# A change to a kernel

A Trainium2 kernel in Tile. Each change is traced through the code before it is run; then its result is given, and at the end why.

## The inputs

From the reference program:

~~~python
D_MODEL = 1024
BATCH = 1
SEQ = 256
DEPTH = 2
GRID_W = 64
CTX_LEN = 256
HEAD_DIM = 64
NA_HEADS = 4
WIN_H = 8
WIN_W = 16
GQA_Q_HEADS = 8
GQA_KV_HEADS = 2
GQA_GROUP = GQA_Q_HEADS // GQA_KV_HEADS
MLA_HEADS = 4
MLA_Q_RANK = 256
MLA_KV_RANK = 128
MLA_NOPE_DIM = 64
MLA_ROPE_DIM = 32
MLA_V_DIM = 64
ROPE_THETA = 10000.0
Q_BLOCK = 128
N_BRANCHES = 3
FFN_DIM = 2816
N_EXPERTS = 8
TOP_K = 2
EXPERT_DIM = 2816
EXPERT_ROW_BLOCK = 256
NORM_EPS = 1e-6
N_DENSE = (DEPTH + 1) // 2
N_MOE = DEPTH // 2
NA_WIDTH = NA_HEADS * HEAD_DIM
GQA_WIDTH = GQA_Q_HEADS * HEAD_DIM
MLA_WIDTH = MLA_HEADS * MLA_V_DIM
KV_SIZES = (NA_WIDTH, NA_WIDTH, GQA_KV_HEADS * HEAD_DIM, GQA_KV_HEADS * HEAD_DIM, MLA_KV_RANK, MLA_ROPE_DIM)
Q_SIZES = (NA_WIDTH, GQA_WIDTH, MLA_Q_RANK)
KV_WIDTH = sum(KV_SIZES)
Q_WIDTH = sum(Q_SIZES)
GATE_WIDTH = N_BRANCHES * D_MODEL
IN_WIDTH = KV_WIDTH + Q_WIDTH + GATE_WIDTH
NA_SCALE = HEAD_DIM ** -0.5
GQA_SCALE = HEAD_DIM ** -0.5
~~~

The reference program's inputs, by name, type and shape:

~~~text
x: float32 [1, 256, 1024]
c: float32 [1, 1024]
ctx: float32 [1, 256, 1024]
c_ctx: float32 [1024]
w_ada: float32 [2, 1024, 6144]
b_ada: float32 [2, 6144]
norm_mix: float32 [2, 1024]
norm_ffn: float32 [2, 1024]
w_in: float32 [2, 1024, 5024]
q_norm_gqa: float32 [2, 64]
k_norm_gqa: float32 [2, 64]
q_lora_norm: float32 [2, 256]
kv_lora_norm: float32 [2, 128]
w_uq: float32 [2, 256, 384]
w_ukv: float32 [2, 128, 512]
rpb: float32 [2, 4, 15, 31]
w_o_na: float32 [2, 256, 1024]
w_o_gqa: float32 [2, 512, 1024]
w_o_mla: float32 [2, 256, 1024]
w_out: float32 [2, 1024, 1024]
w_ffn_gu: float32 [1, 1024, 5632]
w_ffn_dn: float32 [1, 2816, 1024]
w_router: float32 [1, 1024, 8]
w_moe_gu: float32 [1, 8, 1024, 5632]
w_moe_dn: float32 [1, 8, 2816, 1024]
norm_final: float32 [1024]
~~~

## The kernel

This version passes the check below. Parts that the changes do not touch are left out, as marked.

~~~python
from contextlib import ExitStack, contextmanager
import numpy as np
import concourse.bass as bass
import concourse.tile as tile
from concourse import mybir
from concourse.bass import ds
FT = mybir.dt.float32
F16 = mybir.dt.float16
I32 = mybir.dt.int32
AF = mybir.ActivationFunctionType
OP = mybir.AluOpType
AX = mybir.AxisListType
PSUM = bass.MemoryType.PSUM
D = 1024
KD = 8
NTOK = 512
NLAT = 256
FF = 2816
NF = 22
NE = 8
CAP = 96
VW = 416
WS = 2.0 ** 10
AS = 2.0 ** 3
PSC = 2.0 ** 10
US = 1.0 / (WS * AS)
EPS = 1e-6
MASKED = -1e30
MAGIC = float(0x5F1FFFF9)
NEWTON, NEWTON_A = 0.703952253, 2.38924456
CST_W = {}
def _blocks(w):
    k, n = w.shape
    return w.reshape(k // 128, 128, n).transpose(1, 0, 2)
def _chunk_tile(w, col_lists):
    return np.concatenate([_blocks(w[:, c]).reshape(128, -1) for c in col_lists], axis=1)
def _perm():
    return [np.concatenate([np.arange(64) + 64 * c, np.arange(64) + 64 * (4 + c)]) for c in range(4)]
# ... lines 39 to 79 left out
ORDER_IN = ["ckv_kg", "kna", "qna", "v0", "v1", "cq", "qg0", "qg1", "g0_0", "g0_1", "g0_2", "g0_3", "up", "wo0"]
def tile_width(name):
    if name in ("v0", "v1"):
        return 4 * VW
    if name == "up":
        return 1536
    if name.startswith("gw"):
        return 1536 if name[2] == "1" else 1280
    if name.startswith("dn"):
        return 1408
    return 2048
def stream_names(i):
    n = list(ORDER_IN) + [f"gw{b}_{d}" for b in (1, 2) for d in range(8)]
    n += [f"wout{j}" for j in range(4)]
    if i == 0:
        n += [f"gu{f}" for f in range(NF)] + [f"dn{d}_{s}" for d in range(8) for s in range(2)]
    return n
def offsets(names):
    o, off = {}, 0
    for n in names:
        o[n] = off
        off += 128 * tile_width(n)
    return o, off
def rope_tables():
    rows = (np.arange(NLAT) // 64).astype(np.float32)
    cols = (np.arange(NLAT) % 64).astype(np.float32)
    def ang(half):
        n = half // 2
        inv = np.power(np.float32(10000.0), -np.arange(n, dtype=np.float32) / np.float32(n)).astype(np.float32)
        return np.concatenate([rows[:, None] * inv, cols[:, None] * inv], axis=-1).T.astype(np.float32)
    a = ang(32)
    cosg = np.tile(np.cos(a), (4, 1)).astype(np.float32)
    sing = np.tile(np.sin(a), (4, 1)).astype(np.float32)
# ... lines 113 to 121 left out
def const_mats():
# ... lines 123 to 132 left out
    tri = np.tile((np.arange(8)[None, :] < np.arange(8)[:, None]).astype(np.float32).reshape(1, 64), (128, 1))
    slot = np.tile(np.arange(128, dtype=np.float32)[None], (128, 1))
# ... lines 135 to 138 left out
CM = {}
# ... lines 140 to 143 left out
CM_W = _o
CV = {}
# ... lines 146 to 150 left out
CV_W = _o
def vectors(c, c_ctx, b_ada, norm_mix, norm_ffn, norm_final, q_norm, k_norm, q_lora, kv_lora):
    col = lambda v: v.reshape(-1, 128).T
    parts = [np.stack([col(c[0]), col(c_ctx)], axis=2).reshape(128, 16)]
    parts += [col(b_ada[0]), col(b_ada[1]), col(norm_mix[0]), col(norm_mix[1]), col(norm_ffn[0]), col(norm_ffn[1]),
              col(norm_final)]
    for v in (q_norm, k_norm):
        for i in range(2):
            parts.append(np.concatenate([v[i], v[i]])[:, None])
    parts += [col(q_lora[0]), col(q_lora[1]), col(kv_lora[0]), col(kv_lora[1])]
    return np.concatenate(parts, axis=1)
def na_bias(rpb):
    q = np.arange(NLAT)
    r, j = q // 64, q % 64
    col0 = np.clip(j - 8, 0, 48)
    dr = r[None, :] - r[:, None] + 7
    dc = np.clip(j[None, :] - j[:, None], -15, 15) + 15
    inside = (j[None, :] >= col0[:, None]) & (j[None, :] < col0[:, None] + 16)
    b = np.where(inside[None, None], rpb[:, :, dr, dc], np.float32(MASKED))
    return np.ascontiguousarray(b.reshape(2, 4, 2, 128, 256).transpose(3, 0, 2, 1, 4))
def moe_tiles(w_gu, w_dn, w_router):
    g = w_gu.reshape(NE, KD, 128, 2, NF, 128)
    g = g.transpose(0, 4, 2, 3, 1, 5).reshape(NE, NF, 128, 2048)
    d = w_dn.reshape(NE, 22, 128, 2, 512).transpose(0, 3, 1, 2, 4).reshape(NE, 11, 4, 128, 512)
    d = d.transpose(0, 1, 3, 2, 4).reshape(NE, 11, 128, 2048)
    return np.concatenate([g, d], axis=1).reshape(-1), np.ascontiguousarray(_blocks(w_router)).reshape(128, 64)
# ... lines 177 to 198 left out
def trunk(tc, A, out):
    nc = tc.nc
    V, S, T, G = nc.vector, nc.scalar, nc.tensor, nc.gpsimd
    cnt = [0]
    def nm(p="t"):
        cnt[0] += 1
        return f"{p}{cnt[0]}"
    def mul(o, a, b):
        V.tensor_tensor(o, a, b, op=OP.mult)
    def add(o, a, b):
        V.tensor_tensor(o, a, b, op=OP.add)
    def stt(o, a, s, b, op0=OP.mult, op1=OP.mult, **kw):
        return V.scalar_tensor_tensor(o, a, s, b, op0=op0, op1=op1, **kw)
    def split(hi, lo, src, scale):
        h = S.activation(hi, src, AF.Copy, scale=scale)
        return h, stt(lo, src, scale, hi, OP.mult, OP.subtract)
    p0 = tc.alloc_tile_pool(name="p0", bufs=1)
    st = tc.alloc_tile_pool(name="st", bufs=1)
    pp = tc.alloc_tile_pool(name="pp", bufs=1, space=PSUM)
    def psum(tag, bufs):
        return lambda shape=(128, 512), dt=FT: pp.tile(list(shape), dt, tag=tag, bufs=bufs, name=nm("p" + tag))
    pa, pg, pb = psum("a", 4), psum("g", 2), psum("b", 2)
    def dram(name, off, w):
        src = A[name]
        return bass.AP(tensor=src.tensor, offset=src.offset + off, ap=[[w, 128], [1, w]])
    RAW, WB = 4, 3
# ... lines 225 to 227 left out
    issued = [None]
    def take(kind, slots):
        order = [g for g in slots for _ in range(g[2])]
        g = order[turn[kind] % len(order)]
        turn[kind] += 1
        return g
    def new_raw():
        pool, tag, n = take("raw", raw_slots)
        return pool.tile([128, 2048], FT, tag=tag, bufs=n, name=nm("raw"))
    def load_raw(name, off, w=2048):
        raw = new_raw()
        nc.sync.dma_start(raw[:, :w], dram(name, off, w))
        return raw
    def load_w(name, off, w=2048):
        return split_w(load_raw(name, off, w), w)
    def new_parts():
        pool, tag, n = take("wb", wb_slots)
        return [pool.tile([128, 2048], F16, tag=tag + h, bufs=n, name=nm("w" + h)) for h in "hl"]
    @contextmanager
    def behind(*instructions):
        with ExitStack() as stack:
            for i in instructions:
                stack.enter_context(tc.issue_after(i.ins))
            yield
    def split_w(raw, w, parts=None, step=1024):
        if parts is None:
            parts = new_parts()
        hi, lo = parts
        for a in range(0, w, step):
            b = min(w, a + step)
            issued[0] = split(hi[:, a:b], lo[:, a:b], raw[:, a:b], WS)
        return hi, lo
    def prod(ps, sh, sl, mh, ml, first, last):
        T.matmul(ps, sh, mh, start=first, stop=False)
        T.matmul(ps, sh, ml, start=False, stop=False)
        T.matmul(ps, sl, mh, start=False, stop=last)
    def mm3(ps, terms):
        n = len(terms)
        for i, t in enumerate(terms):
            prod(ps, *t, i == 0, i == n - 1)
    vec = p0.tile([128, CV_W], FT, name="vec")
    nc.scalar.dma_start(vec, A["vec"])
    cmat = p0.tile([128, CM_W], FT, name="cmat")
    nc.scalar.dma_start(cmat, A["cmat"])
    xT = p0.tile([128, KD, NTOK], FT, name="xT")
    for k in range(0, KD, 2):
        nc.sync.dma_start(xT[:, k:k + 2, :].rearrange("p a b -> p (a b)"), A["xt"][:, k * 512:(k + 2) * 512])
    ropet = p0.tile([128, 7 * 128], FT, name="ropet")
    rope = ropet[:, :768].rearrange("p (a b) -> p a b", a=3)
    rope_n = ropet[:, 768:].rearrange("p (t c) -> p t c", t=2)
    def cv(n):
        o, w = CV[n]
        return vec[:, o:o + w]
    def cm(n):
        o, w = CM[n]
        return cmat[:, o:o + w]
# ... lines 284 to 286 left out
    ident16 = p0.tile([128, 128], F16, name="ident16")
    V.tensor_copy(ident16, ident)
    cs = p0.tile([128, 8, 2], FT, name="cs")
    cst = p0.tile([128, 16], FT, name="cst")
# ... lines 291 to 294 left out
    c32 = p0.tile([128, 8, 32], FT, name="c32")
    G.memset(c32, 0.0)
    V.tensor_copy(c32[:, :, 0:2], cs)
    mod = [p0.tile([128, 48, 2], FT, name=f"mod{i}") for i in range(2)]
    am = p0.tile([128, 2, 2, 8, 2], FT, name="am")
    sm = p0.tile([128, 2, 2, 8, 2], FT, name="sm")
    rs_n = p0.tile([128, 3, 4], FT, name="rs_n")
    bscale = p0.tile([128, 128], FT, name="bscale")
    V.tensor_scalar(bscale, ident, 8.0 * AS * AS, None, op0=OP.mult)
    def late_consts():
        nc.sync.dma_start(ropet, A["rope"])
    def ada_tile(pool, cb, t):
        raw = load_raw("ada1", t * 128 * 2048)
        for j in range(2):
            ch = 2 * t + j
            for s in range(2):
                if s == 1 and ch >= 16:
                    continue
                scr = pool.tile([128, D], F16, tag="scr", bufs=1, name=nm("scr"))
                stt(scr, raw[:, j * D:(j + 1) * D], 0.5, cb[:, s, :], OP.mult, OP.mult,
                    accum_out=mod[1][:, ch, s:s + 1])
# ... lines 316 to 322 left out
        half, what = divmod(g, 3)
# ... lines 324 to 332 left out
    def ada0_sums(c):
        ps = pg()
        for s in range(2):
            w = load_raw("ada0", (2 * c + s) * 128 * 2048)
            for k in range(4):
                T.matmul(ps[32 * k:32 * k + 32], c32[:, 4 * s + k, :], w[:, 512 * k:512 * k + 512],
                         start=(s == 0), stop=(s == 1))
        row = st.tile([128, 512], FT, tag="sq", bufs=3, name=nm("row"))
        S.copy(row, ps)
        return row
    def ada0_cols(row, ch):
        pm = pb([128, 4, 2])
        for k in range(4):
            T.matmul(pm[:, k], row[:, 128 * k:128 * k + 128], cm("pick"), start=True, stop=True)
        m = mod[0][:, ch:ch + 4, :]
        add(m, pm, cv("b0")[:, ch:ch + 4, None].to_broadcast([128, 4, 2]))
        return m
    def first_mod(half):
        d = slice(4 * half, 4 * half + 4)
        rows = [ada0_sums(2 * half + j) for j in range(2)]
        m = ada0_cols(rows[0], 8 + 4 * half)
        u = am[:, 0, 0, d]
        V.tensor_scalar(u, m, 1.0, AS, op0=OP.add, op1=OP.mult)
        mul(u, u, cv("nm0")[:, d, None].to_broadcast([128, 4, 2]))
        m = ada0_cols(rows[1], 4 * half)
        V.tensor_scalar(sm[:, 0, 0, d], m, AS, None, op0=OP.mult)
    def ada0_jobs():
        q = []
        for c in range(4, 12):
            q.append(lambda c=c: ada0_cols(ada0_sums(c), 4 * c))
            if c % 2:
                q.append(lambda g=c // 2: ada_group(0, g))
        return q
    def ada1_jobs(pool):
        cb = pool.tile([128, 2, D], FT, name="cb")
        cbf = cb.rearrange("p a b -> p (a b)")
        def prep():
            nc.sync.dma_start(cbf, bass.AP(tensor=A["cc"].tensor, offset=A["cc"].offset, ap=[[0, 128], [1, 2 * D]]))
            t = new_raw()
            S.activation(t, cbf, AF.Tanh, scale=0.5)
            stt(cbf, t, 1.0, cbf, OP.add, OP.mult)
# ... lines 374 to 379 left out
    def rsqrt(y, v, t):
        V.tensor_scalar(t.bitcast(I32), v.bitcast(I32), 1, None, op0=OP.logical_shift_right)
        V.tensor_scalar(y.bitcast(I32), t.bitcast(I32), -1.0, MAGIC, op0=OP.mult, op1=OP.add)
        mul(t, y, y)
        stt(t, t, -0.375 * NEWTON, v, OP.mult, OP.mult)
        stt(y, t, 0.375 * NEWTON * NEWTON_A, y, OP.add, OP.mult)
        mul(t, y, y)
        stt(v, t, 64.0 / 9.0, v, OP.mult, OP.mult)
        stt(t, v, -10.0 / 3.0, v, OP.add, OP.mult)
        stt(y, t, 5.0, y, OP.add, OP.mult)
    class Norm:
        def __init__(self, i, half, parts):
            self.i, self.half, self.parts = i, half, parts
            self.o = 128 * parts[0][0]
            self.n = 128 * (parts[-1][1] - parts[0][0])
            self.acc, self.lastsq, self.pr = {}, {}, {}
            self.late = 0
        def square(self, p, k):
            t0, t1 = self.parts[p]
            n = 128 * (t1 - t0)
            if k == 0:
                self.acc[p] = st.tile([128, n], FT, tag="acc", bufs=2, name=nm("acc"))
                S.activation(self.acc[p], xT[:, 0, 128 * t0:128 * t1], AF.Square)
                return
            sq = st.tile([128, 512], FT, tag="sq", bufs=3, name=nm("sq"))[:, :n]
            S.activation(sq, xT[:, k, 128 * t0:128 * t1], AF.Square)
            if self.late and k > self.late:
                self.partial(p, sq, False, k == KD - 1)
                return
            if k < KD - 1:
                add(self.acc[p], self.acc[p], sq)
            else:
                self.lastsq[p] = sq
            if self.late and k == self.late:
                self.ps = [pg([128, 1]), pa([128, 1])]
                self.partial(p, self.acc[p], True, False)
        def stats(self, p):
            self.sums(p)
            self.spread(p)
        def partial(self, p, x, first, last):
            t0, t1 = self.parts[p]
            for t in range(t0, t1):
                c = slice(128 * (t - t0), 128 * (t - t0) + 128)
                T.matmul(self.ps[t - t0], x[:, c], e_one, start=first, stop=last)
# ... lines 424 to 437 left out
        def spread(self, p):
            t0, t1 = self.parts[p]
            pr = pb()
            for t in range(t0, t1):
                T.transpose(pr[:, (t - t0) * 128:(t - t0 + 1) * 128], rs_n[:, 1, t:t + 1].to_broadcast([128, 128]), ident)
            self.pr[p] = pr[:, :128 * (t1 - t0)]
        def alloc(self):
            self.hh = st.tile([128, KD, self.n], F16, name=nm("hh"), tag="hh", bufs=1)
            self.hl = st.tile([128, KD, self.n], F16, name=nm("hl"), tag="hl", bufs=1)
        def apply(self, p, ks=range(KD)):
            t0, t1 = self.parts[p]
            i, half = self.i, self.half
            for k in ks:
                u = st.tile([128, 512], FT, tag="sq", bufs=3, name=nm("hu"))
                for s in range(2):
# ... lines 453 to 459 left out
                    stt(self.hl[:, k, h], uu, sm[:, i, half, k, s:s + 1], self.hh[:, k, h], OP.add, OP.subtract)
    def group(nrm, jobs, ks=range(KD)):
        for k in ks:
            for ps, w, j, c in jobs:
                o = j * 1024 + k * 128
                c = slice(c.start - nrm.o, c.stop - nrm.o)
                prod(ps, w[0][:, o:o + 128], w[1][:, o:o + 128], nrm.hh[:, k, c], nrm.hl[:, k, c],
                     k == 0, k == KD - 1)
    CTX, LAT, ALL = slice(0, 256), slice(256, 512), slice(0, NTOK)
    def token_slice(nrm, p):
        t0, t1 = nrm.parts[p]
        return slice(128 * t0, 128 * t1)
    def residual(ps, d, c, gate, o=0):
        for s in range(2):
            a, b = max(c.start, 256 * (1 - s)), min(c.stop, 256 * (2 - s))
            if a < b:
                stt(xT[:, d, a:b], ps[:, a - o:b - o], gate(s), xT[:, d, a:b], OP.mult, OP.add)
    def start(pool, nrm):
        raw_slots.append((pool, "raw2", 8))
        offs, _ = offsets(stream_names(0))
# ... lines 480 to 489 left out
        jobs = [(p4[0], wa, 0, ALL), (p4[1], wa, 1, ALL), (p4[2], wb, 0, ALL), (p4[3], wb, 1, ALL)]
# ... lines 491 to 496 left out
    def mixer(pool, i, ada_q, nrm, nxt, first=None):
        last = i == 1
# ... lines 499 to 501 left out
        offs, _ = offsets(stream_names(i))
        NF_ = 8 if last else 8
        def ada(n):
            for _ in range(n):
                if ada_q:
                    ada_q.pop(0)()
        def W(name, n=0):
            r = load_w(f"ws{i}", offs[name], tile_width(name))
            ada(n)
            return r
        def ft(name="f"):
            return pool.tile([128, NTOK], FT, tag="f", bufs=NF_, name=nm(name))
        def hl_tile(p, n, name, full=False):
            tag, b = ("h", 36) if not last else (("h", 13) if full else ("hq", 24))
            w = NTOK if full else nq
            return (pool.tile([p, w], F16, tag=tag, bufs=b, name=nm(name)),
                    pool.tile([p, w], F16, tag=tag, bufs=b, name=nm(name)))
        def proj(w, j, c):
            ps = pg()[:, :c.stop - c.start]
            group(nrm, [(ps, w, j, c)])
            return ps
        def up_proj(ps, w, offs_, mov):
            mm3(ps, [(w[0][:, o:o + 128], w[1][:, o:o + 128], m[0], m[1]) for o, m in zip(offs_, mov)])
        macc = pool.tile([128, KD, nq], FT, name=nm("macc"), tag="macc")
# ... lines 526 to 538 left out
        t_q = range(2 if last else 0, 4)
        def keep(ps, c):
            r, q = ft("rq"), ft("sqq")
            S.activation(q[:, c], ps, AF.Square, scale=US)
            V.tensor_scalar(r[:, c], ps, US, None, op0=OP.mult)
            return r, q
        def inv_rms(tiles, sets):
            t0, nt, n = tiles[0], len(tiles), sum(x[1] for x in sets)
            ps = pb([128, nt, n])
            sv = pool.tile([128, 3, nt, n], FT, tag="sv", bufs=3, name=nm("sv"))
# ... lines 549 to 559 left out
        def bcast(rstd, tiles, s, two):
            ps = pb()
            if two:
                xp = ft("xp").rearrange("p (t a b) -> p t a b", t=4, a=2)[:, :len(tiles)]
                S.copy(xp, rstd[:, :, s:s + 2][:, :, :, None].to_broadcast([128, len(tiles), 2, 64]))
            for j, t in enumerate(tiles):
                src = xp[:, j].rearrange("p a b -> p (a b)") if two else rstd[:, j, s:s + 1].to_broadcast([128, 128])
                T.transpose(ps[:, t * 128:(t + 1) * 128], src, ident)
            return ps
        def normed(r, c, ps_r, g):
            stt(r[:, c], r[:, c], g, ps_r[:, c])
        def turned(dst, r, c):
            pr = pg()
            T.matmul(pr[:, :256], cm("rot"), r[:, LAT], start=True, stop=True)
            t2 = ft("rt")[:, :NLAT]
            mul(t2, pr[:, :256], rope[:, 1, :])
            mul(r[:, LAT], r[:, LAT], rope[:, 0, :])
            add(r[:, LAT], r[:, LAT], t2)
            split(dst[0], dst[1], r[:, c], AS)
        def rope32(dst, ps, cl, clat):
            tmp = ft("rt")[:, :NLAT]
            stt(tmp[64:96], ps[96:128, clat], US, rope[96:128, 2, :])
            stt(dst[64:96, clat], ps[64:96, clat], US, rope[64:96, 2, :])
            add(dst[64:96, clat], dst[64:96, clat], tmp[64:96])
            if cl is not None:
                S.activation(dst[64:96, cl], ps[64:96, cl], AF.Copy, scale=US)
# ... lines 586 to 595 left out
        def qna_proj(j):
            if j == 0:
                qna.append(W("qna"))
            k_ = qn2[j]
            ps = proj(qna[0], j, qs)
            split(k_[0], k_[1], ps, AS * US)
            qna.append(k_)
# ... lines 603 to 607 left out
        def head_bias(h):
            b = pool.tile([128, NTOK], FT, tag="b", bufs=4, name=nm("bias")) if last else ft("bias")
            b = b.rearrange("p (t k) -> p t k", t=2)
            src = A["bias"]
            nc.sync.dma_start(b, bass.AP(tensor=src.tensor, offset=src.offset + i * 2048 + h * 256,
                                         ap=[[4096, 128], [1024, 2], [1, 256]]))
            return b
        def load_biases(c):
            for a in range(2):
                biases[2 * c + a] = head_bias(2 * c + a)
        vh = pool.tile([128, 4, 640], F16, name=nm("vh"), tag="vh")
        vl = pool.tile([128, 4, 640], F16, name=nm("vl"), tag="vl")
        krn = pool.tile([128, 4, 32], FT, name=nm("krn"), tag="krn")
        krp = pool.tile([128, 4, 96], FT, name=nm("krp"), tag="krp")
        G.memset(krp, 0.0)
        w0, w1 = W("v0"), W("v1")
        def value(t):
            ps = pa()[:, :VW]
            ts_ = slice(t * 128, t * 128 + 128)
            terms = []
            for k in range(KD):
                ww, o = (w0, VW * k) if k < 4 else (w1, VW * (k - 4))
                terms.append((nrm.hh[:, k, ts_], nrm.hl[:, k, ts_], ww[0][:, o:o + VW], ww[1][:, o:o + VW]))
            mm3(ps, terms)
            split(vh[:, t, :384], vl[:, t, :384], ps[:, :384], AS * US)
            S.activation(krn[:, t] if t >= 2 else krp[:, t, 64:], ps[:, 384:], AF.Copy, scale=US)
# ... lines 634 to 647 left out
        def gate0(d):
            if d % 2 == 0:
                gw[0] = W(f"g0_{d // 2}")
            S.activation(macc[:, d], proj(gw[0], d % 2, qs), AF.Tanh, scale=0.5 * US)
        cnq, qg, km, qm = [], [], [], []
        class Latent:
            def __init__(self):
                self.r, self.q = [], []
            def proj(self):
                if not self.r:
                    self.w = W("cq")
                r, q = keep(proj(self.w, len(self.r), qs), qs)
                self.r.append(r)
                self.q.append(q)
            def sums(self):
                self.rstd = inv_rms(t_q, [(self.q, 1, 256)])
            def spread(self):
                ps = bcast(self.rstd, t_q, 0, 0)
                for j, r in enumerate(self.r):
                    h = hl_tile(128, nq, "cn")
                    stt(r[:, qs], r[:, qs], cv(f"ql{i}")[:, j:j + 1], ps[:, qs])
                    split(h[0], h[1], r[:, qs], AS)
                    cnq.append(h)
        class Grouped:
            def __init__(self, g):
                self.g, self.r, self.q = g, [], []
            def proj(self):
                if not self.r:
                    self.w = W(f"qg{self.g}")
                r, q = keep(proj(self.w, len(self.r), qs), qs)
                self.r.append(r)
                self.q.append(q)
            def sums(self):
                self.rstd = inv_rms(t_q, [([q], 2, 64) for q in self.q])
            def spread(self):
                for j in range(2):
                    normed(self.r[j], qs, bcast(self.rstd, t_q, 2 * j, 1), cv(f"qn{i}"))
            def turn(self):
                for r in self.r:
                    k_ = hl_tile(128, nq, "qg")
                    turned(k_, r, qs)
                    qg.append(k_)
# ... lines 690 to 705 left out
        def mla_keys(hp):
            ps = pg()
            up_proj(ps, gw[1], [1024 + 128 * hp], [cn0])
            for a in range(2):
                split(km[2 * hp + a][0][0:64], km[2 * hp + a][1][0:64], ps[64 * a:64 * a + 64], AS * US)
        def mla_query(h):
            ps = pg()
            up_proj(ps[:, :nq], gw[1], [512 * k + 128 * h for k in range(2)], cnq)
            split(qm[h][0][0:64], qm[h][1][0:64], ps[0:64, :nq], AS * US)
            r32 = ft("r32")
            rope32(r32, ps, None if last else CTX, slice(nq - 256, nq))
            split(qm[h][0][64:96], qm[h][1][64:96], r32[64:96, :nq], AS)
        def mla_values():
            for t in range(4):
                ps = pg()[:, :256]
                ts_ = slice(t * 128, t * 128 + 128)
                mm3(ps, [(cn0[0][:, ts_], cn0[1][:, ts_], gw[1][0][:, 1280:1536], gw[1][1][:, 1280:1536])])
                split(vh[:, t, 384:], vl[:, t, 384:], ps, AS * US)
# ... lines 724 to 728 left out
        def more_pairs():
            for c in range(4):
                pairs.append([(qg[c], 64 * a, kg, 64 * a, 64, 256 + 64 * a, 0.125, None) for a in range(2)] + [qg[c]])
            for c in range(2):
                pairs.append([(qm[2 * c + a], 0, km[2 * c + a], 0, 96, 384 + 128 * c + 64 * a, 96.0 ** -0.5, None)
                              for a in range(2)] + [ym[c]])
        def weights(hd, ps, lat_group):
            nk = 512 if lat_group else 256
            sc = hd[6] / (AS * AS)
            sml = pool.tile([128, 8], FT, tag="sml", bufs=6, name=nm("sml"))
            mx, nb, sums, rc = (sml[:, 2 * j:2 * j + 2] for j in range(4))
            P = [ft("P") for _ in range(2 if lat_group else 1)]
            P = [p[:] for p in P] if lat_group else [P[0][:, :256], P[0][:, 256:]]
# ... lines 742 to 751 left out
            pt = pool.tile([128, 2, 8, 128], F16, tag="pt", bufs=3, name=nm("pt"))
            for t in range(2):
                pn = pool.tile([128, 2, nk], F16, tag="pn", bufs=3, name=nm("pn"))
# ... lines 755 to 789 left out
        def merge0(d):
            if d == 0:
                gw[2] = W("wo0")
            ps = pg()[:, :nq]
            up_proj(ps, gw[2], [256 * d, 256 * d + 128], [p[2] for p in pairs[:2]])
            stt(macc[:, d], macc[:, d], 1.0, ps, OP.add, OP.mult)
# ... lines 796 to 812 left out
        def weave(us, dense):
            n, done = len(us), 0
            for u in range(n + 1):
# ... lines 816 to 820 left out
                jobs = [f for group_ in dense[done:upto] for f in group_]
                for j, f in enumerate(jobs):
                    if u and j == len(jobs) // 2:
                        values(*us[u - 1])
                    f()
                if u and not jobs:
                    values(*us[u - 1])
                done = upto
        f = lambda fn, *a: lambda: fn(*a)
        cq, g0, g1 = Latent(), Grouped(0), Grouped(1)
        prep = [[cq.proj, cq.proj],
# ... lines 832 to 834 left out
                [mla_prep, f(gate0, 2)]]
        if not last:
            load_biases(0)
        weave(units(0, 2), prep)
# ... lines 839 to 848 left out
        def out_proj(ps, w, a, c):
            c = slice(c.start - q0, c.stop - q0)
            up_proj(ps, w, [a * 1024 + k * 128 for k in range(KD)], [(mh[k][:, c], ml[k][:, c]) for k in range(KD)])
        halves = [token_slice(nxt, p) for p in range(len(nxt.parts))]
        def out_chunk(w, d, c):
            ps = (pa if d % 2 else pg)()[:, :c.stop - c.start]
            out_proj(ps, w, d % 2, c)
            residual(ps, d, c, lambda s: mod[i][:, 16 + d, s:s + 1], c.start)
            for p, h in enumerate(halves):
                if c in (qs, h):
                    nxt.square(p, d)
        for j in range(2):
            w = W(f"wout{j}")
            for a in range(2):
                out_chunk(w, 2 * j + a, qs)
        w = [W("wout2"), W("wout3")]
        if last:
            presplit.append(split_w(load_raw("wm", 0), 2048, step=2048))
        for p, c in enumerate(halves):
            for d in range(4, 8):
                out_chunk(w[d // 2 - 2], d, c)
                if last and p == 1 and d > 4:
                    (nxt.spread, lambda q: (nxt.alloc(), nxt.apply(q, range(4))), lambda q: None)[d - 5](0)
            if p == 0:
                (nxt.sums if last else nxt.stats)(0)
        while ada_q:
            ada_q.pop(0)()
    def ffn(pool, ada_q, nrm, nxt):
        offs, _ = offsets(stream_names(0))
        def W(name):
            r = load_w("ws0", offs[name], tile_width(name))
            if ada_q and name not in ("gu0", "gu1", "gu2"):
                ada_q.pop(0)()
            return r
        dh = pool.tile([128, NF, NTOK], F16, name="dh")
        dl = pool.tile([128, NF, NTOK], F16, name="dl")
        def act(f, p_g, p_u):
            t = pool.tile([128, NTOK], FT, tag="ft", bufs=2, name=nm("ft"))
            S.activation(t, p_g, AF.Silu, scale=US)
            mul(t, t, p_u)
            split(dh[:, f], dl[:, f], t, US * AS)
        nrm.alloc()
        w2 = [W("gu0"), W("gu1")]
        p4 = [pa() for _ in range(4)]
        for p in range(2):
# ... lines 894 to 897 left out
            group(nrm, [(p4[2 * f + a][:, c], w2[f], a, c) for f in range(2) for a in range(2)])
        act(0, p4[0], p4[1])
        act(1, p4[2], p4[3])
        for f in range(2, NF):
            w = W(f"gu{f}")
            p_g, p_u = pa(), pa()
            group(nrm, [(p_g, w, 0, ALL)])
            group(nrm, [(p_u, w, 1, ALL)])
            act(f, p_g, p_u)
        for d in range(8):
            ws = [W(f"dn{d}_{s}") for s in range(2)]
            if d == 7:
                while ada_q:
                    ada_q.pop(0)()
            for c in ([ALL] if d < 7 else [token_slice(nxt, p) for p in range(2)]):
                ps = pg()[:, :c.stop - c.start]
                mm3(ps, [(ws[f // 11][0][:, 128 * (f % 11):128 * (f % 11) + 128],
                          ws[f // 11][1][:, 128 * (f % 11):128 * (f % 11) + 128], dh[:, f, c], dl[:, f, c])
                         for f in range(NF)])
                residual(ps, d, c, lambda s: mod[0][:, 40 + d, s:s + 1], c.start)
                for p in range(2):
                    if c == ALL or c == token_slice(nxt, p):
                        nxt.square(p, d)
                if d == 7 and c == CTX:
                    nxt.stats(0)
    n_m0 = Norm(0, 0, [(0, 4)])
# ... lines 924 to 926 left out
    with tc.tile_pool(name="s0", bufs=1, reuse_waits="tile") as pool:
        p4_0 = start(pool, n_m0)
    with tc.tile_pool(name="m0", bufs=1, reuse_waits="tile") as pool:
        mixer(pool, 0, ada0_jobs(), n_m0, n_f0, p4_0)
    with tc.tile_pool(name="f0", bufs=1, reuse_waits="tile") as pool:
        ffn(pool, ada1_jobs(pool), n_f0, n_m1)
    px = tc.alloc_tile_pool(name="px", bufs=1, reuse_waits="tile")
    presplit = []
    wrf = px.tile([128, 64], FT, name="wrf")
    nc.scalar.dma_start(wrf, A["wr"])
    wrh = px.tile([128, 64], F16, name="wrh")
    wrl = px.tile([128, 64], F16, name="wrl")
    split(wrh, wrl, wrf, WS)
    lower = px.tile([128, 128], F16, name="lower")
    V.tensor_copy(lower, cm("lower"))
    ones16 = px.tile([128, 128], F16, name="ones16")
    V.memset(ones16, 1.0)
    with tc.tile_pool(name="m1", bufs=1, reuse_waits="tile") as pool:
        mixer(pool, 1, [], n_m1, n_f1)
    py_ = tc.alloc_tile_pool(name="py", bufs=1, reuse_waits="tile")
    hn = [py_.tile([128, 2, D], F16, name=f"hn{j}") for j in range(2)]
    posm = py_.tile([128, 2, NE], FT, name="posm")
    wsel = py_.tile([128, 2, NE, 2], F16, name="wsel")
    cnti = px.tile([128, 1], I32, name="cnti")
    slot = cm("slot")
    def route(pool):
        nrm = n_f1
        hh, hl = nrm.hh, nrm.hl
        pl = pg([128, 2, 8])
        def logits(t):
            ts_ = slice(128 * t, 128 * t + 128)
            mm3(pl[:, t, :], [(hh[:, k, ts_], hl[:, k, ts_], wrh[:, 8 * k:8 * k + 8], wrl[:, 8 * k:8 * k + 8])
                              for k in range(KD)])
            pts = [pa([128, D], F16) for _ in range(2)]
            for pt, src in zip(pts, (hh, hl)):
                for k in range(KD):
                    T.transpose(pt[:, 128 * k:128 * k + 128], src[:, k, ts_], ident16)
            return pts
# ... lines 965 to 968 left out
        nrm.apply(1)
        with behind(nrm.end):
            for j in range(2):
                c = S.copy(hn[j][:, 0, :], pts[j])
        pts = logits(1)
        with behind(c):
            c = S.copy(hn[1][:, 1, :], pts[1])
        V.tensor_copy(hn[0][:, 1, :], pts[0])
        L = pool.tile([128, 2, 8], FT, name="L")
        V.tensor_scalar(L, pl, US, None, op0=OP.mult)
        cmpt = pool.tile([128, 2, 8, 8], FT, name="cmpt")
        eqt = pool.tile([128, 2, 8, 8], FT, name="eqt")
        tri = cm("tri").rearrange("p (a b) -> p a b", a=8)
        sh = [128, 8, 8]
        for t in range(2):
            other, own = L[:, t, None, :].to_broadcast(sh), L[:, t, :, None].to_broadcast(sh)
            V.tensor_tensor(cmpt[:, t], other, own, op=OP.is_gt)
            V.tensor_tensor(eqt[:, t], other, own, op=OP.is_equal)
            mul(eqt[:, t], eqt[:, t], tri)
        add(cmpt, cmpt, eqt)
        rank = pool.tile([128, 2, 8], FT, name="rank")
        V.tensor_reduce(rank, cmpt, axis=AX.X, op=OP.add)
        sel = pool.tile([128, 2, 8], FT, name="sel")
        V.tensor_scalar(sel, rank, 1.5, None, op0=OP.is_lt)
        sel16 = pool.tile([128, 2, 8], F16, name="sel16")
        V.tensor_copy(sel16, sel)
        pq = pb([128, 3, 8])
        T.matmul(pq[:, 0], lower, sel16[:, 0], start=True, stop=True)
        T.matmul(pq[:, 1], ones16, sel16[:, 0], start=True, stop=False)
        T.matmul(pq[:, 1], lower, sel16[:, 1], start=False, stop=True)
        T.matmul(pq[:, 2], ones16, sel16[:, 0], start=True, stop=False)
        T.matmul(pq[:, 2], ones16, sel16[:, 1], start=False, stop=True)
        stt(posm, pq[:, 0:2], 1.0, sel, OP.add, OP.mult)
        V.tensor_scalar(posm, posm, -1.0, None, op0=OP.add)
        mxc = pool.tile([128, 1], FT, name="mxc")
        V.tensor_reduce(mxc, pq[:, 2], axis=AX.X, op=OP.max)
        V.tensor_copy(cnti, mxc)
        nm1 = pool.tile([128, 2], FT, name="nm1")
        V.tensor_reduce(nm1, L, axis=AX.X, op=OP.max)
        V.tensor_scalar(nm1, nm1, -1.0, None, op0=OP.mult)
        ex = pool.tile([128, 2, 8], FT, name="ex")
        with behind(c):
            for t in range(2):
                e_ = S.activation(ex[:, t], L[:, t], AF.Exp, bias=nm1[:, t:t + 1])
        with behind(e_):
            hi0 = S.activation(presplit[1][0], ahead[0], AF.Copy, scale=WS)
        mul(ex, ex, sel)
        sx = pool.tile([128, 2], FT, name="sx")
        V.tensor_reduce(sx, ex, axis=AX.X, op=OP.add)
# ... lines 1018 to 1020 left out
        V.tensor_copy(wsel[:, :, :, 0], ex)
        with behind(V.tensor_tensor(wsel[:, :, :, 1], ex, wsel[:, :, :, 0], op=OP.subtract)):
            issued[0] = hi0, stt(presplit[1][1], ahead[0], WS, presplit[1][0], OP.mult, OP.subtract)
        def rest(last):
            with behind(last, issued[0][1]):
                idle = pool.tile([128, 1], FT, name="idle")
                S.activation(idle, nm1[:, 0:1], AF.Silu)
                hi = S.activation(presplit[2][0], ahead[1], AF.Copy, scale=WS)
                issued[0] = hi, stt(presplit[2][1], ahead[1], WS, presplit[2][0], OP.mult, OP.subtract)
        return rest
    def slot_matrices(pool, es, pos, w, slots):
        n = len(es)
        P = pool.tile([128, 2, n, CAP], F16, tag=f"P{n}", bufs=1, name=nm("P"))
        for t in range(2):
            sh = [128, n, CAP]
            V.tensor_tensor(P[:, t], slots[:, None, :CAP].to_broadcast(sh), pos(t)[:, :, None].to_broadcast(sh),
                            op=OP.is_equal)
        PT = []
        for a in range(0, n, 2):
            m = min(2, n - a)
            pt = pb([128, 2, NLAT], F16)
            for e in range(m):
                for t in range(2):
                    T.transpose(pt[:CAP, e, 128 * t:128 * t + 128], P[:, t, a + e], ident16)
            if a < 4 < n:
                t_ = st.tile([128, 512], FT, tag="acc", bufs=2, name=nm("PT")).rearrange("p (e t) -> p e t", e=2)[:CAP]
            else:
                t_ = pool.tile([CAP, m, NLAT], FT, tag=f"PT{n}_{a}", bufs=1, name=nm("PT"))
            S.copy(t_, pt[:CAP, :m])
            PT += [t_[:, e] for e in range(m)]
        pw = pb([128, n, 2])[:CAP]
        for e in range(n):
            for t in range(2):
                T.matmul(pw[:, e], P[:, t, e], w(t)[:, e, :], start=(t == 0), stop=(t == 1))
        wsl = pool.tile([CAP, n], FT, tag=f"wsl{n}", bufs=1, name=nm("wsl"))
        V.tensor_reduce(wsl, pw, axis=AX.X, op=OP.add)
        V.tensor_scalar(wsl, wsl, 1.0 / (WS * PSC), None, op0=OP.mult)
        return [(wsl[:, e:e + 1], PT[e], lambda t, e=e: P[:, t, e]) for e in range(n)]
    turned = [None]
    def gather(pool, P):
        xg = pool.tile([128, KD, 2, CAP], F16, tag="xg", bufs=2, name=nm("xg"))
        for j in range(2):
            for h in range(2):
                ps = (pb if h else pa)([128, 4, CAP])
                for k in range(4):
                    for t in range(2):
                        kk = 4 * h + k
                        T.matmul(ps[:, k], hn[j][:, t, 128 * kk:128 * kk + 128], P(t), start=(t == 0), stop=(t == 1))
                turned[0] = S.copy(xg[:, 4 * h:4 * h + 4, j], ps)
        return xg
    def expert(pool, wsl, xg, tile_of, jobs, meanwhile, last=lambda *y: None, halves=(lambda *y: None,) * 2):
        n_hl = NF
        hdh = pool.tile([128, n_hl, CAP], F16, tag="hd", bufs=2, name=nm("hdh"))
        hdl = pool.tile([128, n_hl, CAP], F16, tag="hd", bufs=2, name=nm("hdl"))
        later = [last]
        def catch_up(keep=0):
            while len(later) > keep:
                with behind(*issued[0]):
                    later.pop(0)()
        for b in range(11):
            n, q = (4, b % 2) if b < 10 else (2, 0)
            if q == 0:
                ps = [pa([128, n, CAP]) for _ in range(2)]
            for j in range(2):
                w = tile_of(2 * b + j)
                for a in range(2):
                    for k in range(KD):
                        c = slice(1024 * a + 128 * k, 1024 * a + 128 * k + 128)
                        prod(ps[a][:, 2 * q + j], w[0][:, c], w[1][:, c], xg[:, k, 0], xg[:, k, 1], k == 0, k == KD - 1)
            if b:
                catch_up()
            if q or b == 10:
                t_ = pool.tile([128, 4, CAP], FT, tag="ht", bufs=2, name=nm("ht"))[:, :n]
                f = slice(2 * (b - q), 2 * (b - q) + n)
                S.activation(t_, ps[0], AF.Silu, scale=US)
                mul(t_, t_, ps[1])
                later.append(lambda f=f, t_=t_: split(hdh[:, f], hdl[:, f], t_, US * AS))
            if jobs and b > 1:
                jobs.pop(0)()
        while jobs:
            jobs.pop(0)()
        y = pool.tile([CAP, D], FT, tag="y", bufs=4, name=nm("y"))
        res = None
        def half(n, py):
            S.activation(y[:, 512 * n:512 * n + 512], py, AF.Copy, scale=wsl)
            halves[n](y)
        for j in range(44):
            n, f = divmod(j, NF)
            begin, end = j % NF == 0, j % NF == NF - 1
            if j % 4 == 0:
                w = tile_of(22 + j // 4)
            if j == 4:
                catch_up()
            if j == 12:
                res = meanwhile()
            if j == 32:
                catch_up()
            if begin:
                py = pg()[:CAP]
            c = slice(512 * (j % 4), 512 * (j % 4) + 512)
            T.matmul(py, hdh[:, f], w[0][:, c], start=begin, stop=False)
            T.matmul(py, hdh[:, f], w[1][:, c], start=False, stop=False)
            T.matmul(py, hdl[:, f], w[0][:, c], start=False, stop=end)
            if end:
                later.append(lambda n=n, py=py: half(n, py))
        return y, res, catch_up
    def combine(ys, nrm=None):
        def job(d):
            ps = pb()[:, :NLAT]
            for j, (y, PT) in enumerate(ys):
                T.matmul(ps, y[:, 128 * d:128 * d + 128], PT, start=(j == 0), stop=(j == len(ys) - 1))
            stt(xT[:, d, LAT], ps, g2s[:, d:d + 1], xT[:, d, LAT], OP.mult, OP.add)
            if nrm is not None:
                nrm.square(0, d)
        return [lambda d=d: job(d) for d in range(KD)]
    def finish(nrm):
        ot = new_raw().rearrange("p (k t) -> p k t", k=KD)
        for k in range(KD):
            S.activation(ot[:, k], xT[:, k, LAT], AF.Copy, scale=cv("nfin")[:, k:k + 1])
        nrm.stats(0)
        rows = out.rearrange("(k p) t -> p k t", p=128)
        for h in range(4):
            ks = slice(2 * h, 2 * h + 2)
            mul(ot[:, ks], ot[:, ks], nrm.pr[0][:, None, :].to_broadcast([128, 2, NLAT]))
            (nc.scalar if h % 2 else nc.sync).dma_start(rows[:, ks], ot[:, ks])
    g2s = px.tile([128, 8], FT, name="g2s")
    V.tensor_scalar(g2s, mod[1][:, 40:48, 0], WS, None, op0=OP.mult)
    with (tc.tile_pool(name="mo", bufs=1, reuse_waits="tile") as pool,
          tc.tile_pool(name="mr", bufs=1, reuse_waits="tile") as mr):
        raw_slots.append((mr, "raw2", 6))
        ahead = [load_raw("wm", t * 128 * 2048) for t in range(1, 4)]
        presplit.extend(new_parts() for _ in range(2))
        rest = route(pool)
        raw_slots.extend([(st, "hh", 1), (st, "hl", 1)])
        ys = []
        def moe_w(e, t):
            if e == 0 and t < len(presplit):
                return presplit[t]
            if e == 0 and t <= len(ahead):
                return split_w(ahead[t - 1], 2048, step=2048)
            return split_w(load_raw("wm", (33 * e + t) * 128 * 2048), 2048, step=2048)
        def matrices(a, b):
            return slot_matrices(pool, range(a, b), lambda t: posm[:, t, a:b], lambda t: wsel[:, t, a:b], slot)
        jobs, ys, late = [], [], lambda: None
        with behind(issued[0][0]):
            slots = matrices(0, 1)
            xg = gather(pool, slots[0][2])
        rest(turned[0])
        def other_slots():
            with behind(*issued[0]):
                slots.extend(matrices(1, NE))
        jobs = [other_slots]
        for e in range(NE):
            wsl, PT = slots[e][:2]
            if e == NE - 1:
                nrm = Norm(1, 0, [(2, 4)])
                nrm.late = 3
                expert(pool, wsl, xg, lambda t: moe_w(e, t), jobs, lambda: None, late,
                       [lambda y, n=n: [job() for job in combine([(y, PT)], nrm)[4 * n:4 * n + 4]]
                        for n in range(2)])[2]()
                break
            def next_slots():
                with behind(*issued[0]):
                    return gather(pool, slots[e + 1][2])
            y, xg, late = expert(pool, wsl, xg, lambda t: moe_w(e, t), jobs, next_slots, late)
            ys.append((y, PT))
            if e in (2, NE - 2):
                jobs, ys = combine(ys), []
        finish(nrm)
        del raw_slots[1:]
    most = nc.values_load(cnti[0:1, 0:1], min_val=0, max_val=NLAT)
    with tc.If(most > CAP):
        with tc.tile_pool(name="mo2", bufs=1) as pool, tc.tile_pool(name="dr", bufs=1,
                                                                    space=bass.MemoryType.DRAM) as dp:
            dpos = dp.tile([NE, 128, 2], FT, name="dpos")
            dsel = dp.tile([NE, 128, 4], F16, name="dsel")
# ... lines 1197 to 1200 left out
            for first_slot in range(CAP, NLAT, CAP):
                slot2 = pool.tile([128, 128], FT, tag="slot2", name=nm("slot2"))
                V.tensor_scalar(slot2, slot, float(first_slot), None, op0=OP.add)
                with tc.For_i(0, NE, 1) as e:
                    pe = pool.tile([128, 2], FT, tag="pe", name=nm("pe"))
                    we = pool.tile([128, 2, 2], F16, tag="we", name=nm("we"))
                    nc.sync.dma_start(pe, dpos[ds(e, 1)].rearrange("o p t -> (o p) t"))
                    nc.sync.dma_start(we.rearrange("p a b -> p (a b)"), dsel[ds(e, 1)].rearrange("o p t -> (o p) t"))
                    def tile_of(t):
                        raw = new_raw()
                        nc.sync.dma_start(raw, wm[ds(e, 1), t].rearrange("o p n -> (o p) n"))
                        return split_w(raw, 2048)
                    (wsl, PT, P), = slot_matrices(pool, range(1), lambda t: pe[:, t:t + 1], lambda t: we[:, t:t + 1],
                                                  slot2)
                    xg = gather(pool, P)
                    y, _, late = expert(pool, wsl, xg, tile_of, [], lambda: None)
                    late()
                    for job in combine([(y, PT)]):
                        job()
            nrm = Norm(1, 0, [(2, 4)])
            for k in range(KD):
                nrm.square(0, k)
            finish(nrm)
    return _close(tc, (py_, px, pp, st, p0))
def _close(tc, pools):
    for p in pools:
        p.release()
def kernel(**inputs):
    import concourse.bacc as bacc
    from concourse.bass_utils import run_bass_kernel_spmd
    arrays = host_arrays(**{k: np.asarray(v) for k, v in inputs.items()})
    nc = bacc.Bacc("TRN2", target_bir_lowering=False, num_devices=1)
    A = {k: nc.dram_tensor(f"in_{k}", v.shape, mybir.dt.from_np(v.dtype), kind="ExternalInput").ap()
         for k, v in arrays.items()}
    out = nc.dram_tensor("out_t", (D, NLAT), FT, kind="ExternalOutput").ap()
    with tile.TileContext(nc) as tc:
        trunk(tc, A, out)
    r = run_bass_kernel_spmd(nc, [{f"in_{k}": v for k, v in arrays.items()}], core_ids=[0])
    return np.ascontiguousarray(r.results[0]["out_t"].T)[None]
~~~

## The check

Each version is built for the chip and then run in the instruction-level simulator with its race detector on. The run must end, and the outputs must be finite and agree with the reference within bounds. A version can fail by a data race, a semaphore race, a deadlock, NaN or inf, wrong values, a read of memory that it has not written, or a refusal by the build. The simulator fills memory that was never written with NaN and refuses most reads of bytes that still belong to an earlier tile. Tile gives a tile its slot at its first write; tiles of one tag take their slots in the order in which the code first writes them, while other ready work may be reordered; a deadlock over slots is found when the kernel is built. The race detector takes semaphore waits and drains, with what follows from them, as order. Queue order serves between TensorE's matmuls and transposes, except in the row-tile case below; on another engine it does not order a compute instruction's write after an earlier compute instruction's read, whatever the distance. It also counts as data races, when nothing orders them, two engines on one PSUM bank and 32-partition quadrant, reads included; two matmuls from different row tiles of one tiling mode into one bank and quadrant; and two Pool instructions in which different Q7 cores both read or both write the same 16 partitions, the cores being counted from each operand's start partition. A wait on an engine's compute instruction covers its earlier compute instructions. Most reads of SBUF or PSUM bytes last written under another tensor's name are refused, padding included.

## Change 1, to the kernel above

~~~diff
--- before.py
+++ after.py
@@ -1056,8 +1056,19 @@
         V.tensor_reduce(wsl, pw, axis=AX.X, op=OP.add)
         V.tensor_scalar(wsl, wsl, 1.0 / (WS * PSC), None, op0=OP.mult)
         return [(wsl[:, e:e + 1], PT[e], lambda t, e=e: P[:, t, e]) for e in range(n)]
-    turned = [None]
-    def gather(pool, P):
+    turned, due, tick = [None], [], [0]
+    def put_off(n, job):
+        due.append((tick[0] + n, job))
+    def step(all_=False):
+        tick[0] += 1
+        while due and (all_ or due[0][0] <= tick[0]):
+            job = due.pop(0)[1]
+            if all_:
+                job()
+            else:
+                with behind(*issued[0]):
+                    job()
+    def gather(pool, P, n=0):
         xg = pool.tile([128, KD, 2, CAP], F16, tag="xg", bufs=2, name=nm("xg"))
         for j in range(2):
             for h in range(2):
@@ -1066,35 +1077,36 @@
                     for t in range(2):
                         kk = 4 * h + k
                         T.matmul(ps[:, k], hn[j][:, t, 128 * kk:128 * kk + 128], P(t), start=(t == 0), stop=(t == 1))
-                turned[0] = S.copy(xg[:, 4 * h:4 * h + 4, j], ps)
+                if n:
+                    put_off(n, lambda h=h, j=j, ps=ps: S.copy(xg[:, 4 * h:4 * h + 4, j], ps))
+                else:
+                    turned[0] = S.copy(xg[:, 4 * h:4 * h + 4, j], ps)
         return xg
-    def expert(pool, wsl, xg, tile_of, jobs, meanwhile, last=lambda *y: None, halves=(lambda *y: None,) * 2):
+    def expert(pool, wsl, xg, tile_of, jobs, meanwhile, halves=(lambda *y: None,) * 2):
         n_hl = NF
         hdh = pool.tile([128, n_hl, CAP], F16, tag="hd", bufs=2, name=nm("hdh"))
         hdl = pool.tile([128, n_hl, CAP], F16, tag="hd", bufs=2, name=nm("hdl"))
-        later = [last]
-        def catch_up(keep=0):
-            while len(later) > keep:
-                with behind(*issued[0]):
-                    later.pop(0)()
+        def tile(t):
+            w = tile_of(t)
+            step()
+            return w
+        def act(ps, f):
+            t_ = pool.tile([128, 4, CAP], FT, tag="ht", bufs=2, name=nm("ht"))[:, :f.stop - f.start]
+            S.activation(t_, ps[0], AF.Silu, scale=US)
+            mul(t_, t_, ps[1])
+            put_off(1, lambda: split(hdh[:, f], hdl[:, f], t_, US * AS))
         for b in range(11):
             n, q = (4, b % 2) if b < 10 else (2, 0)
             if q == 0:
                 ps = [pa([128, n, CAP]) for _ in range(2)]
             for j in range(2):
-                w = tile_of(2 * b + j)
+                w = tile(2 * b + j)
                 for a in range(2):
                     for k in range(KD):
                         c = slice(1024 * a + 128 * k, 1024 * a + 128 * k + 128)
                         prod(ps[a][:, 2 * q + j], w[0][:, c], w[1][:, c], xg[:, k, 0], xg[:, k, 1], k == 0, k == KD - 1)
-            if b:
-                catch_up()
             if q or b == 10:
-                t_ = pool.tile([128, 4, CAP], FT, tag="ht", bufs=2, name=nm("ht"))[:, :n]
-                f = slice(2 * (b - q), 2 * (b - q) + n)
-                S.activation(t_, ps[0], AF.Silu, scale=US)
-                mul(t_, t_, ps[1])
-                later.append(lambda f=f, t_=t_: split(hdh[:, f], hdl[:, f], t_, US * AS))
+                put_off(2, lambda ps=ps, f=slice(2 * (b - q), 2 * (b - q) + n): act(ps, f))
             if jobs and b > 1:
                 jobs.pop(0)()
         while jobs:
@@ -1108,13 +1120,9 @@
             n, f = divmod(j, NF)
             begin, end = j % NF == 0, j % NF == NF - 1
             if j % 4 == 0:
-                w = tile_of(22 + j // 4)
-            if j == 4:
-                catch_up()
+                w = tile(22 + j // 4)
             if j == 12:
                 res = meanwhile()
-            if j == 32:
-                catch_up()
             if begin:
                 py = pg()[:CAP]
             c = slice(512 * (j % 4), 512 * (j % 4) + 512)
@@ -1122,16 +1130,21 @@
             T.matmul(py, hdh[:, f], w[1][:, c], start=False, stop=False)
             T.matmul(py, hdl[:, f], w[0][:, c], start=False, stop=end)
             if end:
-                later.append(lambda n=n, py=py: half(n, py))
-        return y, res, catch_up
+                put_off(2, lambda n=n, py=py: half(n, py))
+        return y, res
     def combine(ys, nrm=None):
         def job(d):
             ps = pb()[:, :NLAT]
             for j, (y, PT) in enumerate(ys):
                 T.matmul(ps, y[:, 128 * d:128 * d + 128], PT, start=(j == 0), stop=(j == len(ys) - 1))
-            stt(xT[:, d, LAT], ps, g2s[:, d:d + 1], xT[:, d, LAT], OP.mult, OP.add)
-            if nrm is not None:
-                nrm.square(0, d)
+            def update():
+                stt(xT[:, d, LAT], ps, g2s[:, d:d + 1], xT[:, d, LAT], OP.mult, OP.add)
+                if nrm is not None:
+                    nrm.square(0, d)
+            if nrm is None:
+                put_off(2, update)
+            else:
+                update()
         return [lambda d=d: job(d) for d in range(KD)]
     def finish(nrm):
         ot = new_raw().rearrange("p (k t) -> p k t", k=KD)
@@ -1161,7 +1174,7 @@
             return split_w(load_raw("wm", (33 * e + t) * 128 * 2048), 2048, step=2048)
         def matrices(a, b):
             return slot_matrices(pool, range(a, b), lambda t: posm[:, t, a:b], lambda t: wsel[:, t, a:b], slot)
-        jobs, ys, late = [], [], lambda: None
+        ys = []
         with behind(issued[0][0]):
             slots = matrices(0, 1)
             xg = gather(pool, slots[0][2])
@@ -1175,17 +1188,17 @@
             if e == NE - 1:
                 nrm = Norm(1, 0, [(2, 4)])
                 nrm.late = 3
-                expert(pool, wsl, xg, lambda t: moe_w(e, t), jobs, lambda: None, late,
+                expert(pool, wsl, xg, lambda t: moe_w(e, t), jobs, lambda: None,
                        [lambda y, n=n: [job() for job in combine([(y, PT)], nrm)[4 * n:4 * n + 4]]
-                        for n in range(2)])[2]()
+                        for n in range(2)])
                 break
             def next_slots():
-                with behind(*issued[0]):
-                    return gather(pool, slots[e + 1][2])
-            y, xg, late = expert(pool, wsl, xg, lambda t: moe_w(e, t), jobs, next_slots, late)
+                return gather(pool, slots[e + 1][2], 2)
+            y, xg = expert(pool, wsl, xg, lambda t: moe_w(e, t), jobs, next_slots)
             ys.append((y, PT))
             if e in (2, NE - 2):
                 jobs, ys = combine(ys), []
+        step(True)
         finish(nrm)
         del raw_slots[1:]
     most = nc.values_load(cnti[0:1, 0:1], min_val=0, max_val=NLAT)
@@ -1213,10 +1226,11 @@
                     (wsl, PT, P), = slot_matrices(pool, range(1), lambda t: pe[:, t:t + 1], lambda t: we[:, t:t + 1],
                                                   slot2)
                     xg = gather(pool, P)
-                    y, _, late = expert(pool, wsl, xg, tile_of, [], lambda: None)
-                    late()
+                    y, _ = expert(pool, wsl, xg, tile_of, [], lambda: None)
+                    step(True)
                     for job in combine([(y, PT)]):
                         job()
+                        step(True)
             nrm = Norm(1, 0, [(2, 4)])
             for k in range(KD):
                 nrm.square(0, k)
~~~

### Trace

1. The hunks in order.
 - Hunk 1: `turned` gains `due`, `tick`, `put_off` and `step`, a queue of deferred emissions. `gather` gains `n`.
 - Hunk 2: the gather's PSUM copies (tags a and b) into `xg` may be deferred. `expert` loses `last` and `catch_up`, and gains `tile` and `act`; the Silu, the product (tag ht) and the split into `hdh`/`hdl` are deferred.
 - Hunk 3: the catch-ups at j 4 and 32 go, and `tile(22 + j // 4)` replaces `tile_of`.
 - Hunk 4: `half` (py, tag g, into `y`) is put off by 2; `combine`'s update of `xT` from a b bank is put off when `nrm` is None.
 - Hunks 5 and 6: `late` goes, calls are adapted, and `step(True)` precedes `finish`.
 - Hunk 7: the overflow loop drains with `step(True)`.

2. Tick arithmetic. `tile(t)` emits the weight split, then `step()`. Within one expert the tick after tile t is t+1 plus a base of 33 per expert (22 + 11 tiles). The queue is FIFO and stops at the first head not yet due, so could a `put_off(1, ...)` sit behind a later one? `act` runs inside the step at tick T and appends its split for T+1. Entries made at earlier ticks are due at most T+1, and later ones at T+2. The due times are monotonic, so nothing blocks.

3. Up phase, first trips. After tile 3 (b=1, tick 4) `act` for f 0..3 is due at 6 and is emitted in tile 5; its split follows in tile 6. Middle: b=5 gives tick 12, act in tile 13, split in tile 14. Last: b=9 gives tick 20, act in tile 21 (tick 22), split of f 16..19 in tile 22 (tick 23). For b=10 the tick is 22: act in tile 23 (j=4), split of f 20, 21 in tile 24 (j=8).

4. Are `hdh`/`hdl` read before they are written in code order? `T.matmul(py, hdh[:, f], ...)` reads f=16 at j=16 (tile 26) and f=20 at j=20 (tile 27). The writes came in tiles 22 and 24. Each write precedes its read, so Tile records the dependency.

5. PSUM tag a has 4 buffers. Pairs are taken at b=0, 2, 4, 6, 8, 10. Pair b=4 (tile 8) reuses pair b=0, whose act is emitted in tile 5. Pair b=8 (tile 16) reuses pair b=4, act in tile 13. Pair b=10 (tile 20) reuses pair b=6, whose act comes from tick 16, thus tile 17. A deadlock would need a reuse whose old reader is emitted later than the new first write; none appears here.

6. Deferred gather. `res = meanwhile()` at j=12 runs after tile 25, tick 26. It takes two a and two b tiles, and the four copies are due at 28, which is tile 27 at j=20. Both older a pairs have had their acts emitted by tile 23. The two b buffers are both held until tile 27; is a third b tile requested meanwhile? Combine jobs pop at b=2..9, and the last update (tick 20, due 22) is emitted in tile 21. No other b tile is written between j=12 and j=20. The next expert's first pair takes the remaining two a slots. `xg` has 2 buffers: the copy for e+1 reuses the slot of e-1, whose matmuls are past, and its readers begin in the next expert. The lambdas bind h, j and ps as defaults.

7. Combine jobs. At b=2 the tick is 6, so the update is due at 8 and is emitted in tile 7, before b=3's pop. One b tile is pending at a time. The `update` closure holds its own `ps` and `d`. With eight jobs and pops at b=2..10, none is left over for `while jobs`. In e=0 the single job `other_slots` defers nothing.

8. `half`. n=0 ends at j=21, tick 28, due 30: tile 29, j=28. n=1 ends at j=43, tick 33, due 35: the next expert's tile 1. Are y columns 512..1023 read before that? Combines of e=2 and e=6 begin at b=2, after tile 5. The write is earlier. For tag g, the next py at j=22 or at the next j=0 reuses one whose half is already emitted. Tag y has 4 buffers: e=4 needs e=0 freed (combined during e=3), and e=7 needs e=3 freed by b=9 of e=7, while its first write is at j=28.

9. Tag hd (2 buffers, hdh and hdl). The next expert's first write is its split in tile 6; the last readers of the old pair were at j=43. Tag ht has 2 buffers and each split comes one tick after its act, while acts are at least two ticks apart. Both reuse orders follow code order.

10. Does `behind(*issued[0])` close a cycle? Each deferred job that `step()` emits without `all_` is ordered after the split of the tile just taken, which is earlier in code. That split can wait for a weight slot held by matmuls of an earlier tile; those need only jobs emitted before them. `raw_slots` and `wb_slots` initial lines are left out, but no weight tile's reader is deferred, so their lifetimes do not move. For e=0, tiles 0 to 2 come from `presplit` (three entries) without a new split; `issued[0]` then holds the pair set in `rest`, and `due` is empty until tick 4.

11. Last expert. half 0 at j=28 emits the y activation, then combine jobs 0..3 with `nrm`, whose update is immediate. They read y columns 0..511 only, which were just written. The earlier deferred updates of `xT` ended in tile 21. At k=3 `self.ps = [pg([128, 1]), pa([128, 1])]`: py0 has been read in the same job, py1 holds the other g buffer, and tag a is free since no gather is pending. Tag acc needs a slot of PT tiles, whose readers ended with the jobs. half 1 is due past the last tile, so `step(True)` emits it with jobs 4..7, before `finish`. `PT` and `wsl` still hold expert 7's values after `break`.

12. Names. `def tile(t)` hides the module inside `expert`, where only `pool.tile` is used. `halves` is now the seventh positional argument, and the call passes the list there. `y, xg =` and `y, _ =` match the two results. `rest(turned[0])` follows the first gather with n=0, which sets it.

13. Overflow block. `due` is empty at entry after `step(True)`. Each traced `For_i` body runs gather with n=0 and one expert, then `step(True)` emits half 1 before combine reads y; each job is followed by `step(True)`, so its update is inside the loop body. `issued[0]` is set by tile 0's split in the same body before any deferred job uses it.

14. Engines and races. No new kind of operand appears: ScalarE and VectorE read PSUM, TensorE writes it, and no Pool access is added. Deferral widens the time a bank is held, but each tile owns its bank, and the Trainium skill's rule that engines must not share a bank and quadrant unsynchronised is met by the dependencies of one tile and by slot release. The removed catch-ups carried only issue-order edges, and `step` recreates them.

15. Weighing. No read precedes its write in code order, and no slot is requested before its old readers are emitted. The riskiest new access is the four gather banks held from j=12 to j=20, with both b buffers occupied; it closes because combine updates end in tile 21 and the copies come at tile 27. The forecast is a pass, with residual doubt in the left-out slot lists and in `sums`.

Verdict before the run: it passes the check (chance of passing: 88 in 100).

### Result

The version passed the check. It also gave the right result on a Trainium2 chip.

## Why change 1 passed

A near version deadlocked:

~~~text
DeadlockException: Deadlock detected!
Tile pb2716_23704 (needed by I-23705, InstMatmult from kernel.py::1139) is waiting for a slot of tag 'b' of pool 'pp' (bufs=2); all of that tag's slots are held by pb2714_23700, pb2715_23702.
If the tiles on a line above must be live at the same time, raise bufs= for their tag or give some of them another tag.
  line 1249, in kernel: with tile.TileContext(nc) as tc:
~~~

From that version to this one:

~~~diff
--- before.py
+++ after.py
@@ -1231,4 +1231,5 @@
                     for job in combine([(y, PT)]):
                         job()
+                        step(True)
             nrm = Norm(1, 0, [(2, 4)])
             for k in range(KD):
~~~

The place that could most easily have broken is the overflow block's `for job in combine([(y, PT)]):`. With `nrm` None, each of the KD = 8 jobs now writes a bank from `pb()` and leaves its only reader to `put_off(2, update)`. No `tile(t)` runs between these jobs, so `tick` stands still and no update falls due. Tag b has 2 slots. The `step(True)` inside the loop emits each update right after its matmul, so at most one b tile awaits its reader.

The near version differs only in lacking that line. Its third job writes a third b tile while the updates that free the first two come later in the code. The message fits: pb2716_23704, needed by an InstMatmult, waits on tag 'b' (bufs=2), held by pb2714_23700 and pb2715_23702. It does not print which jobs these are; that they are the first three of one pass is likely. That slots are given at first write in code order is stated under the check; that a slot comes free only after all accesses to its tile is how Tile releases a tile; the slot count comes from the code and the message.

In the main loop the same deferral is safe without that line. Two tiles are taken between pops, so b=2's update (tick 6, due 8) is emitted in tile 7, before b=3's pop.

The trace in hindsight. The forecast was right. Step 13 reached the deciding line but gave it another purpose, "so its update is inside the loop body". It did not count 8 jobs against 2 b slots. Step 15 ranked the gather banks as riskiest, while the near run broke at the overflow jobs.

Step 14 is false in "`step` recreates them": with `all_` true, `job()` runs outside `behind`, so half 1 of the last expert loses the edge that `catch_up` gave it.

The other recounts hold: tiles 5, 6, 7, 21, 23, 24, 27 and 29, and the next expert's tile 1. The pass settles the doubt over the left-out slot lists and `sums` for this check; the chip run, reported separately, gave the right result.

To carry over. When a change defers the reader of a PSUM tile behind a counter, check at every call site, rarely run blocks included, that the counter advances or the queue is drained before the tag's slots run out.
